# Transformer block: gated linear recurrence, differential attention, adaptive norm and convolutional FFN

A Trainium2 kernel in Tile, and a series of changes to it. Each change is traced through the code, then its result is given.

The kernel streams most of its weights through `Weights`: `dma_to` loads raw units, and `split_to` splits each into a high and a low float32r part, in list order, through four `w_hi` and four `w_lo` slots. Each product with a split weight is three matmuls (`mm3`) accumulated in a PSUM bank, which the Scalar or Vector engine then empties. The front part computes adaptive modulation, a convolution with gated recurrence, and a software-pipelined attention over 16 groups, four for each of four heads. The output part projects, normalises and runs a feed-forward network of 22 pieces, where `up` queues Vector and Scalar work as closures in `post`, `drain` pops them between matmuls, and `down` consumes `HH[c]` and `HL[c]`. Data dependences and the release of tile slots order the engines.

## The inputs

The reference program's inputs, by name, type and shape:

~~~text
x_prompt: float32 [1, 1024, 1024]
x_sample: float32 [8, 4, 1024]
cache_k: float32 [1, 40, 128, 4, 2, 64]
cache_v: float32 [1, 40, 128, 4, 128]
page_table: int32 [8, 4]
state_lru_conv: float32 [1, 8, 3, 512]
state_lru_h: float32 [1, 8, 512]
state_ffn_conv: float32 [1, 8, 2, 5632]
c_prompt: float32 [1, 1024]
c_sample: float32 [8, 1024]
g_norm1: float32 [1, 1024]
g_norm2: float32 [1, 1024]
w_ada: float32 [1, 1024, 6144]
b_ada: float32 [1, 6144]
w_in: float32 [1, 1024, 2560]
g_q: float32 [1, 64]
g_k: float32 [1, 64]
lam_q1: float32 [1, 64]
lam_k1: float32 [1, 64]
lam_q2: float32 [1, 64]
lam_k2: float32 [1, 64]
g_subln: float32 [1, 128]
w_out: float32 [1, 1024, 1024]
conv_lru_w: float32 [1, 4, 512]
conv_lru_b: float32 [1, 512]
w_rgate: float32 [1, 8, 64, 64]
b_rgate: float32 [1, 8, 64]
w_igate: float32 [1, 8, 64, 64]
b_igate: float32 [1, 8, 64]
lru_lambda: float32 [1, 512]
w_up: float32 [1, 1024, 5632]
conv_ffn_w: float32 [1, 3, 5632]
conv_ffn_b: float32 [1, 5632]
w_down: float32 [1, 2816, 1024]
~~~

## The kernel

This version passes the check below. Parts that the changes do not touch are left out, as marked.

~~~python
import math
import concourse.bass as bass
import concourse.tile as tile
from concourse import mybir
F32 = mybir.dt.float32
F32R = mybir.dt.float32r
BF16 = mybir.dt.bfloat16
I32 = mybir.dt.int32
AF = mybir.ActivationFunctionType
ALU = mybir.AluOpType
AX = mybir.AxisListType
PSUM = bass.MemoryType.PSUM
D = 1024
SEQ = 1024
NS = 8
DT = 4
SAMP = NS * DT
T = SEQ + SAMP
NK = D // 128
H = 4
LW = 512
FF = 2816
NFF = FF // 128
EPS = 1e-6
LAM0 = 0.8 - 0.6 * math.exp(0.0)
NEG = -1e30
TC = ((0, 384), (384, 384), (768, 288))
LP = 3 + SEQ + NS * 7
LO = LP - 3
LC = ((0, 360), (360, 360), (720, 360))
FP = 2 + SEQ + NS * 6
FO = FP - 2
RAW = 2
UPB = 4
class Weights:
    def __init__(self, nc, pool, units):
        self.nc, self.pool, self.units = nc, pool, units
        self.raw, self.parts = [], []
    def dma_to(self, n):
        while len(self.raw) < min(n, len(self.units)):
            t = self.pool.tile([128, 1024], F32, name="w_raw", tag="w_raw", bufs=RAW)
            self.nc.sync.dma_start(t, self.units[len(self.raw)])
            self.raw.append(t)
    def split_to(self, n):
        while len(self.parts) < min(n, len(self.units)):
            i = len(self.parts)
            self.dma_to(i + 1)
            hi = self.pool.tile([128, 1024], F32R, name="w_hi", tag="w_hi", bufs=4)
            lo = self.pool.tile([128, 1024], F32R, name="w_lo", tag="w_lo", bufs=4)
            self.nc.scalar.activation(hi, self.raw[i], AF.Copy)
            self.nc.gpsimd.tensor_sub(lo, self.raw[i], hi.bitcast(F32))
            self.parts.append((hi, lo))
            self.dma_to(i + 1 + RAW)
    def get(self, i, k=None):
        assert i < len(self.parts), i
        if k is None:
            return self.parts[i]
        return tuple(t.rearrange("p (k c) -> p k c", k=k) for t in self.parts[i])
def columns(t, start, step, n):
    return t[:, start:start + step * (n - 1) + 1:step]
def rsqrt_newton(eng, y, t, x):
    eng.tensor_scalar(y.bitcast(I32), x.bitcast(I32), -0.5, 1597463007.0, op0=ALU.mult, op1=ALU.add)
    for _ in range(3):
        eng.tensor_tensor(t, y, y, op=ALU.mult)
        eng.tensor_tensor(t, t, x, op=ALU.mult)
        eng.tensor_scalar(t, t, -0.5, 1.5, op0=ALU.mult, op1=ALU.add)
        eng.tensor_tensor(y, y, t, op=ALU.mult)
class Build:
    def __init__(self, tc, a):
        self.tc, self.a, self.nc = tc, a, tc.nc
        nc = tc.nc
        self.V, self.S, self.G, self.PE, self.SP = nc.vector, nc.scalar, nc.gpsimd, nc.tensor, nc.sync
    def pool(self, name, bufs=1, **kw):
        return self.tc.tile_pool(name=name, bufs=bufs, reuse_waits="tile", **kw)
    def mm3(self, out, lh, ll, rh, rl, first, last):
        self.PE.matmul(out, lh, rh, start=first, stop=False)
        self.PE.matmul(out, lh, rl, start=False, stop=False)
        self.PE.matmul(out, ll, rh, start=False, stop=last)
    def load(self, pool, name, shape, dt=F32):
        t = pool.tile(shape, dt, name=name)
        self.SP.dma_start(t, self.a[name])
        return t
    def run(self):
# ... lines 84 to 94 left out
        with self.pool("const") as cp, self.pool("weights") as wp, self.pool("acts") as ap_, \
# ... lines 96 to 98 left out
            self.ah = ap_.tile([128, NK, T], F32R, name="act_hi")
            self.al = ap_.tile([128, NK, T], F32R, name="act_lo")
            self.front()
            self.output()
    def front(self):
# ... lines 104 to 110 left out
        ones = self.ones = cp.tile([128, 128], F32, name="ones")
        V.memset(ones, 1.0)
        modT = cp.tile([128, 48, 9], F32, name="modT")
        M = modT.rearrange("p (e k z) s -> p e k z s", e=3, z=2)
# ... lines 115 to 119 left out
        def bank(name, tag, bufs):
            return ps.tile([128, 512], F32, name=name, tag=tag, bufs=bufs)
        xpp = pool("xp")
        xp = xpp.__enter__()
        xT = xp.tile([128, NK, T], F32, name="xT")
# ... lines 125 to 131 left out
        def ada_dma(n):
            while len(wada) < min(n, 24):
                t = ada.tile([128, 4, 512], F32, name="w_ada", tag="w_ada", bufs=3)
                SP.dma_start(t, a["w_ada"][len(wada) // 2, len(wada) % 2])
                wada.append(t)
# ... lines 137 to 139 left out
        csil = ada.tile([128, NK, 32], F32, name="csil")
        S.activation(csil, cT, AF.Silu)
        ms = bank("ms", "mm", 6)
        for k in range(NK):
            sq = xp.tile([128, T], F32, name="sq", tag="row", bufs=3)
# ... lines 145 to 149 left out
        r = xp.tile([128, 3, 16], F32, name="r")
# ... lines 151 to 154 left out
        def ada_mm(q):
            p = bank("ada_ps", "pg", 2)
            for k in range(NK):
                for j in range(4):
                    PE.matmul(p[32 * j:32 * j + 32, :128], csil[:, k], wada[2 * q + k // 4][:, k % 4, 128 * j:128 * j + 128],
                              start=(k == 0), stop=(k == NK - 1))
            ada_dma(2 * q + 5)
            m = ada.tile([128, 128], F32, name="ada_sb", tag="ada_sb", bufs=2)
            V.tensor_copy(m, p[:, :128])
            return m
        def ada_out(q, m):
            p = bank("ada_pt", "pg", 2)
            PE.transpose(p[:, :128], m, ident)
            V.tensor_tensor(modT[:, 4 * q:4 * q + 4, :], p[:, :128].rearrange("p (j s) -> p j s", j=4)[:, :, :9],
                            b_ada[:, 4 * q:4 * q + 4, None].to_broadcast([128, 4, 9]), op=ALU.add)
            e = q // 4
            if e != 1:
                k = 2 * (q % 4)
                sc = M[:, e, k:k + 2, 1]
                V.scalar_tensor_tensor(sc, sc, 1.0, gn[:, e // 2, k:k + 2, None].to_broadcast([128, 2, 9]),
                                       op0=ALU.add, op1=ALU.mult)
        rb = xp.tile([128, T], F32, name="rb")
        m = ada_mm(0)
        bc = [bank(f"bc{i}", "mm", 6) for i in range(3)]
        self.spread(xp, r[:, 1], T, bc, "dg")
        ada_out(0, m)
        for i in range(3):
            n = min(512, T - 512 * i)
            S.activation(rb[:, 512 * i:512 * i + n], bc[i][:, :n], AF.Copy)
        def u_chunk(k):
            t = xp.tile([128, T], F32, name="ut", tag="row", bufs=3)
            t3 = t[:, SEQ:].rearrange("p (s q) -> p s q", s=NS)
            A, B = self.SC1[:, k], self.SH1[:, k]
            V.scalar_tensor_tensor(t[:, :SEQ], xT[:, k, :SEQ], A[:, 0:1], rb[:, :SEQ], op0=ALU.mult, op1=ALU.mult)
            V.tensor_tensor(t3, xT[:, k, SEQ:].rearrange("p (s q) -> p s q", s=NS),
                            A[:, 1:, None].to_broadcast([128, NS, DT]), op=ALU.mult)
            V.tensor_tensor(t[:, SEQ:], t[:, SEQ:], rb[:, SEQ:], op=ALU.mult)
            V.tensor_tensor(t3, t3, B[:, 1:, None].to_broadcast([128, NS, DT]), op=ALU.add)
            S.activation(ah[:, k, :SEQ], t[:, :SEQ], AF.Identity, bias=B[:, 0:1])
            S.activation(ah[:, k, SEQ:], t[:, SEQ:], AF.Copy)
            V.scalar_tensor_tensor(al[:, k, :SEQ], t[:, :SEQ], B[:, 0:1], ah[:, k, :SEQ].bitcast(F32),
                                   op0=ALU.add, op1=ALU.subtract)
            V.tensor_tensor(al[:, k, SEQ:], t[:, SEQ:], ah[:, k, SEQ:].bitcast(F32), op=ALU.subtract)
        W.split_to(2)
        lx01 = [[bank(f"lx{m}{i}", "mm", 6) for i in range(3)] for m in range(2)]
        def lx_chunks(k):
            for m in range(2):
                hi, lo = W.get(m, NK)
                for i, (t0, tw) in enumerate(TC):
                    self.mm3(lx01[m][i][:, :tw], hi[:, k], lo[:, k], ah[:, k, t0:t0 + tw], al[:, k, t0:t0 + tw],
                             k == 0, k == NK - 1)
        for q in range(4):
            u_chunk(2 * q)
            u_chunk(2 * q + 1)
            if q < 3:
                m = ada_mm(q + 1)
                lx_chunks(2 * q)
                ada_out(q + 1, m)
                lx_chunks(2 * q + 1)
            else:
                lx_chunks(2 * q)
                lx_chunks(2 * q + 1)
        xpp.__exit__(None, None, None)
        self.ada_q = 4
        def ada_next():
            q = self.ada_q
            if q < 12:
                self.ada_q += 1
                m = ada_mm(q)
                return lambda: ada_out(q, m)
            return lambda: None
        lpp = pool("lru")
        lp = lpp.__enter__()
# ... lines 228 to 233 left out
        wg = lp.tile([128, 2, 4, 128], F32, name="wg", tag="gl", bufs=1)
        SP.dma_start(wg, a["w_gates"])
        wgh = ada.tile([128, 2, 4, 128], F32R, name="wgh")
        wgl = ada.tile([128, 2, 4, 128], F32R, name="wgl")
        lco = lp.tile([128, 4, 27], F32, name="lco")
        lho = lp.tile([128, 4, 9], F32, name="lho")
        def row(name, bufs):
            return lp.tile([128, LO], F32, name=name, tag=name, bufs=bufs)
        def proj(unit):
            hi, lo = W.get(unit, NK)
            b = [bank(f"pj{i}", "mm", 6) for i in range(3)]
            for i, (t0, tw) in enumerate(TC):
                for k in range(NK):
                    self.mm3(b[i][:, :tw], hi[:, k], lo[:, k], ah[:, k, t0:t0 + tw], al[:, k, t0:t0 + tw],
                             k == 0, k == NK - 1)
            return b
        X, XC, XH, XL, T1, T2 = {}, {}, {}, {}, {}, {}
        def evac(m, b):
            x = X[m] = lp.tile([128, LP], F32, name="lx", tag="lx", bufs=2)
            xs = x[:, 3 + SEQ:].rearrange("p (s q) -> p s q", s=NS)
            G.memset(x[:, 0:3], 0.0)
            G.tensor_copy(xs[:, :, 0:3], lcs[:, m])
            S.activation(x[:, 3:387], b[0][:, :384], AF.Copy)
            S.activation(x[:, 387:771], b[1][:, :384], AF.Copy)
            S.activation(x[:, 771:1027], b[2][:, :256], AF.Copy)
            S.activation(xs[:, :, 3:7], b[2][:, 256:288].rearrange("p (s q) -> p s q", s=NS), AF.Copy)
            G.tensor_copy(lco[:, m, 0:3], x[:, SEQ:SEQ + 3])
            G.tensor_copy(lco[:, m, 3:].rearrange("p (s q) -> p s q", s=NS), xs[:, :, 4:7])
        def conv(m):
            x, xc = X[m], row("xc", 2)
            XC[m] = xc
            S.activation(xc, x[:, 0:LO], AF.Identity, scale=cw[:, m, 0:1], bias=cb[:, m:m + 1])
            for j in range(1, 4):
                V.scalar_tensor_tensor(xc, x[:, j:j + LO], cw[:, m, j:j + 1], xc, op0=ALU.mult, op1=ALU.add)
        def conv_b(m):
            xc = XC[m]
            XH[m] = lp.tile([128, LO], F32R, name="xh", tag="xh", bufs=1)
            XL[m] = lp.tile([128, LO], F32R, name="xl", tag="xl", bufs=1)
            S.activation(XH[m], xc, AF.Copy)
            V.tensor_tensor(XL[m], xc, XH[m].bitcast(F32), op=ALU.subtract)
        def gates(m):
            T1[m], T2[m] = row("t1", 1), row("t2", 3)
            for gi in range(2):
                dst = (T1, T2)[gi][m]
                for c0, cn in LC:
                    p = bank("pg", "pg", 2)
                    self.mm3(p[:, :cn], wgh[:, gi, m], wgl[:, gi, m], XH[m][:, c0:c0 + cn], XL[m][:, c0:c0 + cn],
                             True, True)
                    S.activation(dst[:, c0:c0 + cn], p[:, :cn], AF.Tanh, scale=0.5, bias=hb[:, gi, m:m + 1])
        def chain(m):
            th, t2, xc = T1[m], T2[m], XC[m]
            E, R = row("e", 1), row("rt", 1)
            S.activation(E, th, AF.Exp, scale=sp[:, 1, m:m + 1], bias=sp[:, 1, m:m + 1])
            S.activation(th, th, AF.Tanh, scale=sp[:, 0, m:m + 1], bias=sp[:, 0, m:m + 1])
            V.tensor_scalar(E, E, 0.5, 0.5, op0=ALU.mult, op1=ALU.add)
            V.scalar_tensor_tensor(R, th, 1.0, E, op0=ALU.add, op1=ALU.mult)
            V.scalar_tensor_tensor(E, R, 2.0, E, op0=ALU.subtract, op1=ALU.mult)
            S.activation(R, th, AF.Sqrt)
            V.scalar_tensor_tensor(t2, t2, 1.0, xc, op0=ALU.add, op1=ALU.mult)
            V.scalar_tensor_tensor(xc, th, 1.0, E, op0=ALU.subtract, op1=ALU.mult)
            V.scalar_tensor_tensor(t2, t2, -1.0, E, op0=ALU.mult, op1=ALU.mult)
            V.tensor_tensor(t2, t2, R, op=ALU.mult)
            av, gv = columns(xc, SEQ + 3, 7, NS), columns(t2, SEQ + 3, 7, NS)
            t = lp.tile([128, NS], F32, name="t0", tag="t0", bufs=2)
            V.tensor_tensor(t, av, h0[:, m], op=ALU.mult)
            V.tensor_tensor(gv, gv, t, op=ALU.add)
            V.memset(av, 0.0)
            V.tensor_tensor_scan(t2, xc, t2, 0.0, op0=ALU.mult, op1=ALU.add)
            G.tensor_copy(lho[:, m, 0:1], t2[:, SEQ - 1:SEQ])
            G.tensor_copy(lho[:, m, 1:], columns(t2, SEQ + 6, 7, NS))
        GL = {}
        def gelu(m, b, pl, tag, bufs):
            GL[m] = pl.tile([128, T], F32, name="gl", tag=tag, bufs=bufs)
            for i, (t0, tw) in enumerate(TC):
                S.activation(GL[m][:, t0:t0 + tw], b[i][:, :tw], AF.Gelu_apprx_tanh)
        def lru_out(m, hp, hs):
            V.tensor_tensor(GL[m][:, :SEQ], GL[m][:, :SEQ], hp, op=ALU.mult)
            gv = GL[m][:, SEQ:].rearrange("p (s q) -> p s q", s=NS)
            for s, h in hs:
                V.tensor_tensor(gv[:, s], gv[:, s], h, op=ALU.mult)
            SP.dma_start(a["scr_l"][m], GL[m])
        def samples(t):
            s7 = t[:, SEQ + 3:SEQ + 52].rearrange("p (s q) -> p s q", q=7)
            return [(slice(0, 7), s7[:, :, 0:4]), (slice(7, 8), t[:, None, SEQ + 52:SEQ + 56])]
        sp = lp.tile([128, 2, 4], F32, name="sp")
        e = lp.tile([128, 4, 4], F32, name="sp_e")
        hb = lp.tile([128, 2, 4], F32, name="hb")
        def softplus():
            e1, e2, e3, s = (e[:, i] for i in range(4))
            V.tensor_scalar(hb, bg, 0.5, None, op0=ALU.mult)
            V.tensor_scalar(e1, lamb, -1.0, None, op0=ALU.mult)
            V.tensor_tensor(e2, e1, lamb, op=ALU.min)
            S.activation(e2, e2, AF.Exp)
            V.tensor_scalar(e1, e1, 0.0, None, op0=ALU.max)
            V.tensor_scalar(e3, e2, 2.0, None, op0=ALU.add)
            V.reciprocal(e3, e3)
            V.tensor_tensor(e2, e2, e3, op=ALU.mult)
            V.tensor_tensor(e3, e2, e2, op=ALU.mult)
            V.tensor_scalar(s, e3, 2.0 / 17, 2.0 / 15, op0=ALU.mult, op1=ALU.add)
            for n in (13, 11, 9, 7, 5, 3, 1):
                V.tensor_tensor(s, s, e3, op=ALU.mult)
                V.tensor_scalar(s, s, 2.0 / n, None, op0=ALU.add)
            V.tensor_tensor(s, s, e2, op=ALU.mult)
            V.tensor_tensor(s, s, e1, op=ALU.add)
            V.tensor_scalar(sp[:, 0], s, 2.0, None, op0=ALU.mult)
            V.tensor_scalar(sp[:, 1], s, -4.0, None, op0=ALU.mult)
        S.activation(wgh, wg, AF.Copy)
        V.tensor_tensor(wgl, wg, wgh.bitcast(F32), op=ALU.subtract)
        W.split_to(4)
        evac(0, lx01[0])
        conv(0)
        conv_b(0)
        softplus()
        evac(1, lx01[1])
        conv(1)
        o = ada_next()
        b2 = proj(2)
        o()
        o = ada_next()
        gates(0)
        conv_b(1)
        o()
        W.split_to(5)
        chain(0)
        evac(2, b2)
        b3 = proj(3)
        conv(2)
        W.split_to(6)
        o = ada_next()
        gates(1)
        conv_b(2)
        o()
        chain(1)
        evac(3, b3)
        b = proj(4)
        gelu(0, b, lp, "gl", 1)
        W.split_to(7)
        o = ada_next()
        gates(2)
        o()
        lru_out(0, T2[0][:, :SEQ], samples(T2[0]))
        conv(3)
        conv_b(3)
        o = ada_next()
        b = proj(5)
        o()
        gelu(1, b, lp, "gl", 1)
        W.split_to(8)
        lru_out(1, T2[1][:, :SEQ], samples(T2[1]))
        chain(2)
# ... lines 384 to 397 left out
        self.qsT = sq_.tile([128, H, SAMP], F32, name="qsT")
        self.ksT = sq_.tile([128, H, SAMP], F32, name="ksT")
        self.vsn = sq_.tile([SAMP, 512], F32, name="vsn")
        lam = self.lam = cp.tile([128, 1], F32, name="lam_")
        lamt = sq_.tile([128, 3, 64], F32, name="lamt")
        vpp = pool("v", side="right")
        vp = vpp.__enter__()
        vh = [vp.tile([128, 8, 256], F32R, name=f"vh{b}") for b in range(2)]
        vl = [vp.tile([128, 8, 256], F32R, name=f"vl{b}") for b in range(2)]
        stage = lambda name: vp.tile([128, 2, 256], F32, name=name, tag="stage", bufs=3)
# ... lines 408 to 414 left out
        def project_half(p, x, i, unit, half):
            hi, lo = W.get(unit + half, 4)
            n = min(128, T - 128 * i)
            s = slice(128 * i, 128 * i + n)
            for k in range(4):
                kk = 4 * half + k
                self.mm3(p[:n, x], ah[:, kk, s], al[:, kk, s], hi[:, k], lo[:, k], kk == 0, kk == NK - 1)
        def two(b):
            return b.rearrange("p (x c) -> p x c", x=2)
        def v_block(bl, hook):
# ... lines 425 to 440 left out
            S.activation(self.vsn[:, bl * 256:(bl + 1) * 256], p[:SAMP, 0], AF.Copy)
        v_block(0, lambda pr: (chain(3), SP.dma_start(a["scr_h"], T2[3])) if pr == 1 else
                (W.split_to(11) if pr == 2 else None))
        SP.dma_start(a["v_s_o"][:, 0:256], self.vsn[:, 0:256])
        lpp.__exit__(None, None, None)
        SP.dma_start(a["lru_conv_o"], lco)
        SP.dma_start(a["lru_h_o"], lho)
        v_block(1, lambda pr: W.split_to(13) if pr == 2 else None)
        SP.dma_start(a["v_s_o"][:, 256:], self.vsn[:, 256:])
        app = pool("att")
        p = app.__enter__()
        gqk = self.load(p, "g_qk", [128, 2, 64])
        cs = self.load(p, "rope", [128, 9, 2, 16])
        idb = p.tile([128, 128], BF16, name="idb")
        mkb = p.tile([128, 128], BF16, name="mkb")
        mk = stage("mk").rearrange("p x c -> p (x c)")[:, :128]
        SP.dma_start(mk, a["maskT"])
        G.tensor_copy(idb, ident)
        G.tensor_copy(mkb, mk)
        g64 = "p x (g d) -> p (x g) d"
        def normed(b, X, n, st):
            S.activation(st, b, AF.Copy)
            sq = stage("qk_sq")[:n, :X]
            S.activation(sq, st, AF.Square)
            ms = p.tile([128, 3, 8], F32, name="qk_ms", tag="qk_ms", bufs=2)
            ms, y, t = (ms[:n, j, :4 * X] for j in range(3))
            V.tensor_reduce(ms, sq.rearrange(g64, d=64), axis=AX.X, op=ALU.add)
            G.tensor_scalar(ms, ms, 1.0 / 64, EPS, op0=ALU.mult, op1=ALU.add)
            rsqrt_newton(G, y, t, ms)
            return y
        def normed_b(y, i0, X, n, st):
            V.tensor_tensor(st.rearrange(g64, d=64), st.rearrange(g64, d=64), y[:, :, None].to_broadcast([n, 4 * X, 64]),
                            op=ALU.mult)
            for x in range(X):
                s4 = st[:, x].rearrange("p (z c d) -> p z c d", z=2, d=64)
                G.tensor_tensor(s4, s4, gqk[:n, :, None, :].to_broadcast([n, 2, 2, 64]), op=ALU.mult)
            rt = p.tile([128, 2, 2, 4, 16], F32, name="rp", tag="rp", bufs=1)[:n, :, :X]
            q16 = st.rearrange("p x (g d) -> p x g d", d=64)[:, :, :, 0:16]
            def tab(z, a0, a1):
                return cs[:n, i0:i0 + X, z, None, a0:a1].to_broadcast([n, X, 4, a1 - a0])
            G.tensor_tensor(rt[:, 0], q16, tab(0, 0, 16), op=ALU.mult)
            G.tensor_tensor(rt[:, 1, :, :, 0:8], q16[:, :, :, 8:16], tab(1, 0, 8), op=ALU.mult)
            G.tensor_tensor(rt[:, 1, :, :, 8:16], q16[:, :, :, 0:8], tab(1, 8, 16), op=ALU.mult)
            G.tensor_tensor(q16, rt[:, 0], rt[:, 1], op=ALU.add)
        PS, ST, QA, KA, KL, Y = {}, {}, {}, {}, {}, {}
        qbank = [lambda: bank("qk_ps", "mm", 6)]
        tbank = [lambda: bank("qk_pt", "mm", 6)]
        def qk_mm(g, piece):
            h, pr = divmod(g, 4)
            if piece == 0:
                PS[g] = two(qbank[0]())
            project_half(PS[g], piece // 2, 2 * pr + piece // 2, 11 + 2 * h, piece % 2)
        def qk_norm(g):
            h, pr = divmod(g, 4)
            st = ST[g] = stage("qk_st")
            Y[g] = normed(PS.pop(g), 2, 128, st)
        def qk_norm_b(g):
            h, pr = divmod(g, 4)
            st = ST[g]
            normed_b(Y.pop(g), 2 * pr, 2, 128, st)
            SP.dma_start(a["k_o"][pr][:, :, h * 128:(h + 1) * 128], st[:, :, 128:])
        def qk_T(g):
            st = ST.pop(g)
            b = two(tbank[0]())
            for x in range(2):
                for z in range(2):
                    PE.transpose(b[:, z, x * 128:(x + 1) * 128], st[:, x, z * 128:(z + 1) * 128], ident)
            qa = QA[g] = p.tile([128, 2, 256], F32R, name="QA", tag="QA", bufs=2)
            ka = KA[g] = p.tile([128, 2, 256], F32R, name="KA", tag="KA", bufs=5)
            kl = KL[g] = p.tile([128, 256], F32R, name="KL", tag="KL", bufs=5)
            for c in range(2):
                me, ot = slice(64 * c, 64 * c + 64), slice(64 - 64 * c, 128 - 64 * c)
                S.activation(qa[me, c], b[me, 0], AF.Copy, scale=0.125)
                S.activation(ka[me, c], b[me, 1], AF.Copy)
                V.scalar_tensor_tensor(qa[ot, c], b[me, 0], 0.125, qa[me, c].bitcast(F32),
                                       op0=ALU.mult, op1=ALU.subtract)
                V.tensor_tensor(kl[me], b[me, 1], ka[me, c].bitcast(F32), op=ALU.subtract)
                S.activation(ka[ot, c], b[me, 1], AF.Copy)
        for g in range(2):
            for i in range(4):
                qk_mm(g, i)
            qk_norm(g)
            if g == 0:
                qk_norm_b(0)
        W.split_to(15)
        qk_T(0)
        psp.__exit__(None, None, None)
        psp = pool("ps_b", space=PSUM)
        ps = psp.__enter__()
        qbank[0] = lambda: ps.tile([128, 512], F32, name="qk_ps", tag="qkv", bufs=1)
        tbank[0] = lambda: ps.tile([128, 512], F32, name="qk_pt", tag="pt", bufs=2)
        EX, PD, PT, PO = {}, {}, {}, {}
        def score(g, x, c):
            h, pr = divmod(g, 4)
            n = (2 * pr + x + 1) * 128
            b = ps.tile([128, 1024], F32, name="s_ps", tag="s", bufs=2)
            me = slice(64 * c, 64 * c + 64)
            q = QA[g][:, c, x * 128:(x + 1) * 128]
            for kp in range(pr + 1):
                w = min(256, n - kp * 256)
                o = b[:, kp * 256:kp * 256 + w]
                last = kp == pr
                PE.matmul(o, q, KA[4 * h + kp][:, c, :w], start=True, stop=False, skip_group_check=True)
                PE.matmul(o, q[me], KL[4 * h + kp][me, :w], start=False, stop=not last, skip_group_check=True)
            PE.matmul(b[:, n - 128:n], idb, mkb, start=False, stop=True, skip_group_check=True)
            if c == 0:
                EX[g, x, "l"] = p.tile([128, 4], F32, name="ls", tag="ls", bufs=4)
            l = EX[g, x, "l"]
            V.tensor_reduce(l[:, c:c + 1], b[:, :n], axis=AX.X, op=ALU.max, negate=True)
            e = EX[g, x, c] = p.tile([128, 1024], F32, name="p_e", tag=f"p_e{c}", bufs=4 if c == 0 else 2)
            S.activation(e[:, :n], b[:, :n], AF.Exp, bias=l[:, c:c + 1], accum_out=l[:, 2 + c:3 + c])
        def combine(g, x):
            h, pr = divmod(g, 4)
            n = (2 * pr + x + 1) * 128
            l, p0, p1 = EX.pop((g, x, "l")), EX.pop((g, x, 0)), EX.pop((g, x, 1))
            V.reciprocal(l[:, 2:4], l[:, 2:4])
            V.tensor_tensor(l[:, 3:4], l[:, 3:4], lam, op=ALU.mult)
            S.activation(p1[:, :n], p1[:, :n], AF.Copy, scale=l[:, 3:4])
            V.scalar_tensor_tensor(p0[:, :n], p0[:, :n], l[:, 2:3], p1[:, :n], op0=ALU.mult, op1=ALU.subtract)
            PD[g, x] = p0
        def pv_T(g, b):
            last = b == g % 4
            t = ps.tile([128, 512], F32, name="p_pt", tag="pt", bufs=2)
# ... lines 564 to 568 left out
            th = p.tile([128, 512], F32R, name="pTh", tag="pTh", bufs=2)
            tl = p.tile([128, 512], F32R, name="pTl", tag="pTl", bufs=2)
# ... lines 571 to 573 left out
        def pv(g, b):
            h, pr = divmod(g, 4)
            last = b == pr
            if b == 0:
                PO[g] = ps.tile([128, 256], F32, name="pv_ps", tag="pv", bufs=1)
# ... lines 579 to 586 left out
            if last:
                ot = p.tile([128, 256], F32, name="oT", tag="oT", bufs=1)
                S.activation(ot, PO.pop(g), AF.Copy)
                S.dma_start(a["scr_o"][h][:, pr * 256:(pr + 1) * 256], ot)
        def lg_piece(i, half):
# ... lines 592 to 598 left out
            if half:
                t = p.tile([128, 384], F32, name="gl3", tag="gl3", bufs=1)
                S.activation(t[:, :tw], b[:, :tw], AF.Gelu_apprx_tanh)
                S.dma_start(a["scr_l"][3][:, t0:t0 + tw], t[:, :tw])
        NG = 4 * H
        for g in range(NG):
            h, pr = divmod(g, 4)
            if g + 2 < NG:
                fill = [lambda i=i: qk_mm(g + 2, i) for i in range(4)]
            elif g + 2 == NG:
                fill = [lambda i=i: lg_piece(i // 2, i % 2) for i in range(4)]
            else:
# ... lines 611 to 613 left out
            Ps = [lambda b=b: pv(g - 1, b) for b in range(nT)]
            def pop(l):
                if l:
                    l.pop(0)()
            if pr == 2:
                b = ps.tile([128, 1024], F32, name="ss_ps", tag="s", bufs=2)
                for hf in range(2):
                    project_half(two(b[:, :512]), 0, 8, 11 + 2 * h, hf)
                W.split_to((17, 19, 21, 23)[h])
                ss = stage("qk_ss")
                ys = normed(b[:SAMP, None, :256], 1, SAMP, ss[:SAMP, 0:1])
            score(g, 0, 0)
            score(g, 0, 1)
            if g + 1 < NG:
                qk_norm_b(g + 1)
            pop(fill)
            pop(Ts)
            score(g, 1, 0)
            pop(fill)
            pop(Ts)
            pop(Ps)
            if pr == 2:
                normed_b(ys, 8, 1, SAMP, ss[:SAMP, 0:1])
                SP.dma_start(a["k_s_o"][:, h * 128:(h + 1) * 128], ss[:SAMP, 0, 128:])
            score(g, 1, 1)
            combine(g, 0)
            pop(fill)
            pop(Ts)
            pop(Ps)
            if g + 1 < NG:
                qk_T(g + 1)
            pop(fill)
            pop(Ts)
            pop(Ps)
            combine(g, 1)
            pop(Ps)
            if pr == 2:
                b = two(tbank[0]())
                for z in range(2):
                    PE.transpose(b[:, z, :SAMP], ss[:SAMP, 0, z * 128:(z + 1) * 128], ident[:SAMP, :SAMP])
                S.activation(self.qsT[:, h], b[:, 0, :SAMP], AF.Copy, scale=0.125)
                S.activation(self.ksT[:, h], b[:, 1, :SAMP], AF.Copy)
            if g + 2 < NG:
                qk_norm(g + 2)
# ... lines 658 to 670 left out
    def spread(self, pl, r, n, banks, tag, width=512):
        for t in range((n + 127) // 128):
            w = min(128, n - 128 * t)
            d = pl.tile([128, 128], F32, name=tag, tag=tag, bufs=2)
            self.V.tensor_scalar(d[:w, :w], self.ident[:w, :w], r[:w, t:t + 1], None, op0=ALU.mult)
            b, o = divmod(128 * t, width)
            self.PE.matmul(banks[b][:, o:o + w], self.ones[:w], d[:w, :w], start=True, stop=True,
                           skip_group_check=True)
    def sample_attention(self, p, pp):
# ... lines 680 to 688 left out
        idx = p.tile([128, 32], I32, name="idx")
        G.tensor_scalar(idx, pti, 128.0, None, op0=ALU.mult)
        G.tensor_tensor(idx, idx, iota.to_broadcast([128, 32]), op=ALU.add)
        qblk = p.tile([128, NS, H, 32], F32, name="qblk")
# ... lines 693 to 698 left out
        crow = p.tile([128, 1], F32, name="crow")
        V.scalar_tensor_tensor(crow, rowc[:, 1:2], self.lam, rowc[:, 0:1], op0=ALU.mult, op1=ALU.add)
        pages = {}
        def gather(i):
# ... lines 703 to 705 left out
            t = pages[i] = p.tile([128, 4, 512], F32, name="page", tag="page", bufs=2)
# ... lines 707 to 709 left out
        def bank(name):
            return pp.tile([128, 512], F32, name=name, tag="sa", bufs=2)
# ... lines 712 to 716 left out
        for g in range(2):
# ... lines 718 to 727 left out
            e = p.tile([128, 544], F32, name="sa_e", tag="sa_e", bufs=1)
            mx = p.tile([128, 4], F32, name="sa_mx", tag="sa_mx", bufs=2)
# ... lines 730 to 739 left out
            dm = p.tile([128, 64], F32, name="sa_d", tag="sa_d", bufs=1)
# ... lines 741 to 747 left out
            pts = p.tile([128, 5, 64], F32, name="sa_pts", tag="sa_pts", bufs=1)
# ... lines 749 to 760 left out
            o = p.tile([128, 128], F32, name="sa_o", tag="sa_o", bufs=1)
# ... lines 762 to 767 left out
            sq = p.tile([128, 128], F32, name="sa_sq", tag="sa_sq", bufs=1)
            ms = p.tile([128, 4], F32, name="sa_ms", tag="sa_mx", bufs=2)
# ... lines 770 to 777 left out
            ot = p.tile([128, H, 16], F32, name="sa_ot", tag="sa_ot", bufs=1)
# ... lines 779 to 783 left out
    def output(self):
# ... lines 785 to 787 left out
        x2 = xpp.__enter__().tile([128, NK, T], F32, name="x2")
        def accumulate(b, m, i, gt, prev, pl):
            t0, tw = TC[i]
            w = min(tw, SEQ - t0)
            V.scalar_tensor_tensor(x2[:, m, t0:t0 + w], b[:, :w], gt[:, m, 0:1], prev[:, :w], op0=ALU.mult, op1=ALU.add)
            if tw > w:
                t = pl.tile([128, SAMP], F32, name="acc_s", tag="acc_s", bufs=2)
                V.tensor_tensor(t.rearrange("p (s q) -> p s q", s=NS), b[:, w:tw].rearrange("p (s q) -> p s q", s=NS),
                                gt[:, m, 1:, None].to_broadcast([128, NS, DT]), op=ALU.mult)
                V.tensor_tensor(x2[:, m, SEQ:], t, prev[:, w:tw], op=ALU.add)
        with pool("wo") as p, pool("ps_c", space=PSUM) as pp:
            gsubT = p.tile([128, 1], F32, name="gsubT")
            cat = {}
            def wo_load(i, src):
                t0, tw = TC[i]
                cat[i] = p.tile([128, 4, 384], F32, name="cat", tag="cat", bufs=1)
                SP.dma_start(cat[i][:, :, :tw], a[src][:, :, t0:t0 + tw].rearrange("m p t -> p m t"))
            def lru_cat(i):
# ... lines 806 to 809 left out
                hs = p.tile([128, 384], F32, name="hs3", tag="xres", bufs=3)
# ... lines 811 to 821 left out
            def att_cat_a(i):
# ... lines 823 to 825 left out
                sq = p.tile([128, 4, 384], F32, name="o_sq", tag="o_sq", bufs=1)
                S.activation(sq[:, :, :w], cat[i][:, :, :w], AF.Square)
                nt = w // 128
                b = pp.tile([128, 512], F32, name="o_ms", tag="ms", bufs=1)
# ... lines 830 to 833 left out
                r = p.tile([128, 3, 12], F32, name="o_r", tag="o_r", bufs=1)
# ... lines 835 to 841 left out
            def att_cat_b(i, r, h):
# ... lines 843 to 845 left out
                b = pp.tile([128, 512], F32, name="o_bc", tag="bc", bufs=1)
# ... lines 847 to 850 left out
            def groups(i, mg, u0, k0, prev, after=None):
                t0, tw = TC[i]
                bs = [pp.tile([128, 512], F32, name="wo_ps", tag="wo", bufs=4) for _ in range(4)]
# ... lines 854 to 864 left out
            def residual(i):
                t0, tw = TC[i]
                def get(m):
                    t = p.tile([128, 384], F32, name="xres", tag="xres", bufs=3)
                    SP.dma_start(t[:, :tw], a["xT"][m][:, t0:t0 + tw])
                    return t
                return get
# ... lines 872 to 885 left out
            def norm2(i):
                t0, tw = TC[i]
                b = pp.tile([128, 512], F32, name="n2_ms", tag="ms", bufs=1)
# ... lines 889 to 893 left out
                r = p.tile([128, 3, 4], F32, name="n2_r", tag="n2_r", bufs=1)
# ... lines 895 to 899 left out
                bc = pp.tile([128, 512], F32, name="n2_bc", tag="bc", bufs=1)
                self.spread(p, r[:, 1], tw, [bc], "dg")
                return bc
            def u2(i, bc):
                t0, tw = TC[i]
                w = min(tw, SEQ - t0)
                A, B = self.SC2, self.SH2
                for k in range(NK):
                    t = p.tile([128, 384], F32, name="u2t", tag="u2t", bufs=2)
# ... lines 909 to 913 left out
                if tw > w:
                    t = p.tile([128, NK, SAMP], F32, name="u2s", tag="u2s", bufs=1)
# ... lines 916 to 923 left out
            def squares(i, mg):
                t0, tw = TC[i]
                for m in range(4 * mg, 4 * mg + 4):
                    if m == 0:
                        acc[i] = p.tile([128, 384], F32, name="n2_acc", tag="n2_acc", bufs=2)
                        S.activation(acc[i][:, :tw], x2[:, m, t0:t0 + tw], AF.Square)
                    else:
                        q = p.tile([128, 384], F32, name="n2_sq", tag="n2_sq", bufs=2)
                        S.activation(q[:, :tw], x2[:, m, t0:t0 + tw], AF.Square)
                        G.tensor_tensor(acc[i][:, :tw], acc[i][:, :tw], q[:, :tw], op=ALU.add)
            for i in range(3):
# ... lines 935 to 941 left out
                if i < 2:
                    r = att_cat_a(i + 1)
                    for h in range(H):
                        att_cat_b(i + 1, r, h)
                groups(i, 1, 24, 0, prev, step if i < 2 else lambda k: W.split_to(29 + k))
                squares(i, 1)
                if i < 2:
# ... lines 949 to 951 left out
        with pool("ffn") as p, pool("ps_d", space=PSUM) as pp:
# ... lines 953 to 955 left out
            fo = p.tile([128, 2 * NFF, 18], F32, name="fo")
            HH, HL, post = {}, {}, []
            def drain(n):
                while n and post:
                    post.pop(0)()
                    n -= 1
            def up_mm(ci, tcs, b):
                hi, lo = W.get(self.ffn_unit["u", ci], NK)
                for i in tcs:
                    t0, tw = TC[i]
                    for k in range(NK):
                        self.mm3(b[i][:, :tw], hi[:, k], lo[:, k], ah[:, k, t0:t0 + tw], al[:, k, t0:t0 + tw],
                                 k == 0, k == NK - 1)
            def up_post(ci, b, Y):
                x = p.tile([128, FP], F32, name="fx", tag="fx", bufs=2)
                xs = x[:, 2 + SEQ:].rearrange("p (s q) -> p s q", s=NS)
                G.memset(x[:, 0:2], 0.0)
                G.tensor_copy(xs[:, :, 0:2], fst[:, ci])
                S.activation(x[:, 2:386], b[0][:, :384], AF.Copy)
                S.activation(x[:, 386:770], b[1][:, :384], AF.Copy)
                S.activation(x[:, 770:1026], b[2][:, :256], AF.Copy)
                S.activation(xs[:, :, 2:6], b[2][:, 256:288].rearrange("p (s q) -> p s q", s=NS), AF.Copy)
                G.tensor_copy(fo[:, ci, 0:2], x[:, SEQ:SEQ + 2])
                G.tensor_copy(fo[:, ci, 2:].rearrange("p (s q) -> p s q", s=NS), xs[:, :, 4:6])
                y = p.tile([128, FO], F32, name="fy", tag="fy", bufs=3)
                Y.append(y)
                S.activation(y, x[:, 0:FO], AF.Identity, scale=fw[:, ci, 0:1], bias=fb[:, ci:ci + 1])
                for j in range(1, 3):
                    post.append(lambda j=j: V.scalar_tensor_tensor(y, x[:, j:j + FO], fw[:, ci, j:j + 1], y,
                                                                   op0=ALU.mult, op1=ALU.add))
            def product(c, Y):
                g, v = Y
                def smp(y):
                    return (y[:, SEQ + 2:SEQ + 44].rearrange("p (s q) -> p s q", q=6)[:, :, 0:4],
                            y[:, SEQ + 44:SEQ + 48])
                def mul():
                    S.activation(g, g, AF.Silu)
                    hp = p.tile([128, T], F32, name="fh", tag="fh", bufs=1)
                    V.tensor_tensor(hp[:, :SEQ], g[:, :SEQ], v[:, :SEQ], op=ALU.mult)
                    (g7, g1), (v7, v1) = smp(g), smp(v)
                    V.tensor_tensor(hp[:, SEQ:SEQ + 28].rearrange("p (s q) -> p s q", q=4), g7, v7, op=ALU.mult)
                    V.tensor_tensor(hp[:, SEQ + 28:], g1, v1, op=ALU.mult)
                    HH[c] = p.tile([128, T], F32R, name="hh", tag="hh", bufs=3)
                    HL[c] = p.tile([128, T], F32R, name="hl", tag="hl", bufs=3)
                    S.activation(HH[c], hp, AF.Copy)
                    post.insert(0, lambda: V.tensor_tensor(HL[c], hp, HH[c].bitcast(F32), op=ALU.subtract))
                post.append(mul)
            def up(c, first=False):
                Y = []
                if first:
                    b = [[pp.tile([128, 512], F32, name="up", tag=("up", "dn")[z], bufs=4) for _ in range(3)]
                         for z in range(2)]
                    for tcs in ((0, 1), (2,)):
                        for z in range(2):
                            up_mm(2 * c + z, tcs, b[z])
                    W.split_to(self.ffn_unit["u", 2 * c + 1] + 3)
                    for z in range(2):
                        up_post(2 * c + z, b[z], Y)
                else:
                    for z in range(2):
                        b = [pp.tile([128, 512], F32, name="up", tag="up", bufs=UPB) for _ in range(3)]
                        for i in range(3):
                            up_mm(2 * c + z, (i,), b)
                            if i == 0:
                                W.split_to(self.ffn_unit["u", 2 * c + z] + 4)
                            drain(2)
                        up_post(2 * c + z, b, Y)
                product(c, Y)
            def down(cs, last):
                us = [W.get(self.ffn_unit["d", c]) for c in cs]
                n = 0
                for m in range(NK):
                    for i, (t0, tw) in enumerate(TC):
                        b = pp.tile([128, 512], F32, name="dn", tag="dn", bufs=8 - UPB)
                        for j, c in enumerate(cs):
                            s = slice(128 * m, 128 * m + 128)
                            self.mm3(b[:, :tw], us[j][0][:, s], us[j][1][:, s], HH[c][:, t0:t0 + tw], HL[c][:, t0:t0 + tw],
                                     j == 0, j == len(cs) - 1)
                        accumulate(b, m, i, self.GT2, x2[:, m, t0:t0 + tw], p)
                        n += 1
                        if n % 5 == 0:
                            drain(1)
                    if last:
                        SP.dma_start(a["yT"][m], x2[:, m])
                        if n == 6:
                            W.split_to(self.ffn_unit["d", cs[0]] + 4)
                W.split_to(self.ffn_unit["d", cs[-1]] + 3)
            up(0, True)
            up(1)
            drain(99)
            nb = NFF // 2
            for b in range(nb):
                if b + 1 < nb:
                    up(2 * b + 2)
                down((2 * b, 2 * b + 1), b == nb - 1)
                if b + 1 < nb:
                    up(2 * b + 3)
                drain(99)
            SP.dma_start(a["ffn_conv_o"], fo)
        xpp.__exit__(None, None, None)
        self.sqp.__exit__(None, None, None)
def kernel(**inputs):
# ... lines 1058 to 1060 left out
    def c(x):
        return np.ascontiguousarray(x)
    def feat(x):
        n = x.shape[-1] // 128
        y = x.reshape(x.shape[:-1] + (n, 128))
        return c(np.moveaxis(y, (-1, -2), (0, 1)))
# ... lines 1067 to 1071 left out
    def cols(w, c0, n):
        return w[:, :, c0:c0 + n].transpose(1, 0, 2)
# ... lines 1074 to 1093 left out
    def ff_order(x):
        y = x.reshape(x.shape[:-1] + (2, NFF, 128))
        y = np.moveaxis(y, (-1, -2, -3), (0, 1, 2))
        return c(y.reshape((128, 2 * NFF) + x.shape[:-1]))
    pos = np.concatenate([np.arange(SEQ), np.tile(512 + np.arange(DT), NS)]).astype(f32)
# ... lines 1099 to 1144 left out
    args = {k: nc.dram_tensor(k, v.shape, mybir.dt.from_np(v.dtype), kind="ExternalInput").ap() for k, v in ins.items()}
    for k, v in outs.items():
        kind = "ExternalOutput"
        t = nc.dram_tensor(k, (8, 128, 512) if k in ("k_o", "v_o") else v, F32, kind=kind).ap()
        args[k] = t.rearrange("(r x) p c -> r p x c", x=2) if k in ("k_o", "v_o") else t
    for k in ("scr_l", "scr_o"):
        args[k] = nc.dram_tensor(k, (4, 128, T), F32, kind="Internal").ap()
    args["scr_h"] = nc.dram_tensor("scr_h", (128, LO), F32, kind="Internal").ap()
# ... lines 1153 to 1156 left out
    def states(o, n, w):
        q = o.transpose(2, 1, 0).reshape(-1, n * 128)
        return c(q[:w].reshape(1, 1, w, -1)), c(q[w:].reshape(1, NS, w, -1))
# ... lines 1160 to 1169 left out
~~~

## The check

Each version is built for the chip and then run in the instruction-level simulator with its race detector on. The run must end, and the outputs must be finite and agree with the reference within bounds. A version can fail by a data race (a PSUM bank conflict among them), a semaphore race, a deadlock, NaN or inf, wrong values, a read of memory that it has not written, or a refusal by the build. The simulator fills memory that was never written with NaN and refuses most reads of bytes that still belong to an earlier tile. Tile gives a tile its slot at its first write; tiles of one tag take their slots in the order in which the code first writes them, while other ready work may be reordered; a deadlock over slots is found when the kernel is built.

## Change 1, to the kernel above

~~~diff
--- before.py
+++ after.py
@@ -956,9 +956,8 @@
             fo = p.tile([128, 2 * NFF, 18], F32, name="fo")
             HH, HL, post = {}, {}, []
             def drain(n):
-                while n and post:
+                for _ in range(min(n, len(post))):
                     post.pop(0)()
-                    n -= 1
             def up_mm(ci, tcs, b):
                 hi, lo = W.get(self.ffn_unit["u", ci], NK)
                 for i in tcs:
~~~

`drain` now fixes its number of pops at entry as the smaller of `n` and the current length of `post`, in place of testing both before each pop. Two things are to be checked: whether every `HL[c]`, including `HL[21]`, is written ahead of the `down` matmuls that read it, and whether the closures that `mul` inserts into `post` run in an order that suits the `hh` and `hl` slots.

`mul` writes `HH[c]` and then calls `post.insert(0, ...)` with the closure that holds the write of `HL[c]`. `up(21)` starts with `post` empty, queues two convolution steps, drains them in the first `drain(2)` of its second half, and queues two more steps and `mul`: three closures. `drain(99)` takes `min(99, 3)`, runs both steps and `mul`, and returns with the inserted closure still queued. `HL[1]`, `HL[3]` and so on to `HL[19]` are left over in the same way, but the first `drain(2)` of the next `up` pops them ahead of `down`.

With `b == 10` no `up` follows. `down((20, 21), True)` goes straight to `mm3`, whose second matmul reads `HL[21]`, and its first `drain(1)` comes at `n == 5`. Five output tiles therefore read a tile that has no write before them, while the three `hl` slots hold earlier pieces.

Insertion at index 0 keeps first writes of `hh` and `hl` in the order of `c`, so the rotation of slots is sound. The kernel reads bytes of `hl` that still belong to an earlier tile, and a chip would multiply by them too.

Verdict: it reads memory that it has not written, or goes out of bounds.

Result: the version read memory that it had not written, or went out of bounds.

~~~text
RuntimeError: Attempt to read data for sbuf tensor hl_14162 (id: 1189) accessed memory that's potentially conflicting with
  - hl_13260 (line 998, 
~~~

## Change 2, to the kernel above

~~~diff
--- before.py
+++ after.py
@@ -31,7 +31,6 @@
 FP = 2 + SEQ + NS * 6
 FO = FP - 2
 RAW = 2
-UPB = 4
 class Weights:
     def __init__(self, nc, pool, units):
         self.nc, self.pool, self.units = nc, pool, units
@@ -457,19 +456,15 @@
         SP.dma_start(mk, a["maskT"])
         G.tensor_copy(idb, ident)
         G.tensor_copy(mkb, mk)
-        g64 = "p x (g d) -> p (x g) d"
-        def normed(b, X, n, st):
-            S.activation(st, b, AF.Copy)
-            sq = stage("qk_sq")[:n, :X]
-            S.activation(sq, st, AF.Square)
+        def normed(b, i0, X, n, st):
+            S.activation(st, b, AF.Square)
             ms = p.tile([128, 3, 8], F32, name="qk_ms", tag="qk_ms", bufs=2)
             ms, y, t = (ms[:n, j, :4 * X] for j in range(3))
-            V.tensor_reduce(ms, sq.rearrange(g64, d=64), axis=AX.X, op=ALU.add)
+            g64 = "p x (g d) -> p (x g) d"
+            V.tensor_reduce(ms, st.rearrange(g64, d=64), axis=AX.X, op=ALU.add)
             G.tensor_scalar(ms, ms, 1.0 / 64, EPS, op0=ALU.mult, op1=ALU.add)
             rsqrt_newton(G, y, t, ms)
-            return y
-        def normed_b(y, i0, X, n, st):
-            V.tensor_tensor(st.rearrange(g64, d=64), st.rearrange(g64, d=64), y[:, :, None].to_broadcast([n, 4 * X, 64]),
+            V.tensor_tensor(st.rearrange(g64, d=64), b.rearrange(g64, d=64), y[:, :, None].to_broadcast([n, 4 * X, 64]),
                             op=ALU.mult)
             for x in range(X):
                 s4 = st[:, x].rearrange("p (z c d) -> p z c d", z=2, d=64)
@@ -482,7 +477,7 @@
             G.tensor_tensor(rt[:, 1, :, :, 0:8], q16[:, :, :, 8:16], tab(1, 0, 8), op=ALU.mult)
             G.tensor_tensor(rt[:, 1, :, :, 8:16], q16[:, :, :, 0:8], tab(1, 8, 16), op=ALU.mult)
             G.tensor_tensor(q16, rt[:, 0], rt[:, 1], op=ALU.add)
-        PS, ST, QA, KA, KL, Y = {}, {}, {}, {}, {}, {}
+        PS, ST, QA, KA, KL = {}, {}, {}, {}, {}
         qbank = [lambda: bank("qk_ps", "mm", 6)]
         tbank = [lambda: bank("qk_pt", "mm", 6)]
         def qk_mm(g, piece):
@@ -493,12 +488,8 @@
         def qk_norm(g):
             h, pr = divmod(g, 4)
             st = ST[g] = stage("qk_st")
-            Y[g] = normed(PS.pop(g), 2, 128, st)
-        def qk_norm_b(g):
-            h, pr = divmod(g, 4)
-            st = ST[g]
-            normed_b(Y.pop(g), 2 * pr, 2, 128, st)
-            SP.dma_start(a["k_o"][pr][:, :, h * 128:(h + 1) * 128], st[:, :, 128:])
+            normed(PS.pop(g), 2 * pr, 2, 128, st)
+            G.dma_start(a["k_o"][pr][:, :, h * 128:(h + 1) * 128], st[:, :, 128:])
         def qk_T(g):
             st = ST.pop(g)
             b = two(tbank[0]())
@@ -520,8 +511,6 @@
             for i in range(4):
                 qk_mm(g, i)
             qk_norm(g)
-            if g == 0:
-                qk_norm_b(0)
         W.split_to(15)
         qk_T(0)
         psp.__exit__(None, None, None)
@@ -619,22 +608,20 @@
                 b = ps.tile([128, 1024], F32, name="ss_ps", tag="s", bufs=2)
                 for hf in range(2):
                     project_half(two(b[:, :512]), 0, 8, 11 + 2 * h, hf)
+                ss = stage("qk_ss")
+                S.activation(ss[:SAMP, 1], b[:SAMP, :256], AF.Copy)
                 W.split_to((17, 19, 21, 23)[h])
-                ss = stage("qk_ss")
-                ys = normed(b[:SAMP, None, :256], 1, SAMP, ss[:SAMP, 0:1])
             score(g, 0, 0)
             score(g, 0, 1)
-            if g + 1 < NG:
-                qk_norm_b(g + 1)
+            if pr == 2:
+                normed(ss[:SAMP, 1:2], 8, 1, SAMP, ss[:SAMP, 0:1])
+                G.dma_start(a["k_s_o"][:, h * 128:(h + 1) * 128], ss[:SAMP, 0, 128:])
             pop(fill)
             pop(Ts)
             score(g, 1, 0)
             pop(fill)
             pop(Ts)
             pop(Ps)
-            if pr == 2:
-                normed_b(ys, 8, 1, SAMP, ss[:SAMP, 0:1])
-                SP.dma_start(a["k_s_o"][:, h * 128:(h + 1) * 128], ss[:SAMP, 0, 128:])
             score(g, 1, 1)
             combine(g, 0)
             pop(fill)
@@ -1003,30 +990,28 @@
             def up(c, first=False):
                 Y = []
                 if first:
-                    b = [[pp.tile([128, 512], F32, name="up", tag=("up", "dn")[z], bufs=4) for _ in range(3)]
-                         for z in range(2)]
+                    b = [[pp.tile([128, 512], F32, name="up", tag="up", bufs=6) for _ in range(3)] for _ in range(2)]
                     for tcs in ((0, 1), (2,)):
                         for z in range(2):
                             up_mm(2 * c + z, tcs, b[z])
-                    W.split_to(self.ffn_unit["u", 2 * c + 1] + 3)
                     for z in range(2):
                         up_post(2 * c + z, b[z], Y)
+                    W.split_to(self.ffn_unit["u", 2 * c + 1] + 3)
                 else:
                     for z in range(2):
-                        b = [pp.tile([128, 512], F32, name="up", tag="up", bufs=UPB) for _ in range(3)]
+                        b = [pp.tile([128, 512], F32, name="up", tag="up", bufs=6) for _ in range(3)]
                         for i in range(3):
                             up_mm(2 * c + z, (i,), b)
-                            if i == 0:
-                                W.split_to(self.ffn_unit["u", 2 * c + z] + 4)
                             drain(2)
                         up_post(2 * c + z, b, Y)
+                        W.split_to(self.ffn_unit["u", 2 * c + z] + 3)
                 product(c, Y)
             def down(cs, last):
                 us = [W.get(self.ffn_unit["d", c]) for c in cs]
                 n = 0
                 for m in range(NK):
                     for i, (t0, tw) in enumerate(TC):
-                        b = pp.tile([128, 512], F32, name="dn", tag="dn", bufs=8 - UPB)
+                        b = pp.tile([128, 512], F32, name="dn", tag="dn", bufs=2)
                         for j, c in enumerate(cs):
                             s = slice(128 * m, 128 * m + 128)
                             self.mm3(b[:, :tw], us[j][0][:, s], us[j][1][:, s], HH[c][:, t0:t0 + tw], HL[c][:, t0:t0 + tw],
~~~

The change folds `normed_b` into `normed`, which squares into `st` and rereads `b`, moves the key stores to `G`, gives `up` six PSUM banks and `dn` two, and shifts several `W.split_to` calls. Two things are to be checked: whether `b` keeps its unscaled values until `normed` multiplies them, and whether each `W.get` finds its unit split without a circular wait on the `w_hi` and `w_lo` slots.

`normed` squares `b` into `st`, reduces `st`, and then `V.tensor_tensor` overwrites `st` from `b` and `y`; none of these writes `b`. In the main loop `b` is a `qkv` bank with one slot. The next `qk_mm` with piece 0 writes a new tile, so its first matmul waits until the multiply has released the bank, and the multiply needs no later matmul. For samples `b` is the copy `ss[:SAMP, 1:2]`, while the result goes to `ss[:SAMP, 0:1]`.

`split_to` goes by index through four slots, the kernel above passes with them, and units stand in order of first use. Call the pair of one `up` u and u+1. The call after the first half splits through u+2 and the call after the second through u+3, the pair asked for next. `down` ends by splitting two past its second unit. Units u+2 and u+3 take the slots of u-2 and u-1, whose matmuls were issued earlier, so no split waits on its own reader. The call with `(17, 19, 21, 23)[h]` still follows the last matmuls on the two units whose slots it takes. Six `up` and two `dn` banks make eight.

Verdict: it passes the check.

Result: the version passed the check.

## Change 3, on top of change 2

~~~diff
--- before.py
+++ after.py
@@ -1018,12 +1018,10 @@
                                      j == 0, j == len(cs) - 1)
                         accumulate(b, m, i, self.GT2, x2[:, m, t0:t0 + tw], p)
                         n += 1
-                        if n % 5 == 0:
+                        if n % 3 == 0:
                             drain(1)
                     if last:
                         SP.dma_start(a["yT"][m], x2[:, m])
-                        if n == 6:
-                            W.split_to(self.ffn_unit["d", cs[0]] + 4)
                 W.split_to(self.ffn_unit["d", cs[-1]] + 3)
             up(0, True)
             up(1)
~~~

In `down`, `drain(1)` now runs after every third output tile instead of every fifth, and the `W.split_to` call at `n == 6` in the last block is removed. Two things are to be checked: whether every unit that `W.get` takes is split without that call, and whether closures drained earlier find free `hh`, `hl` and `fh` slots while `down` still reads `HH[c]` and `HL[c]`.

The deleted call stood under `if last:`, after `us = [W.get(self.ffn_unit["d", c]) for c in cs]` had taken the units of pieces 20 and 21. `get` asserts `i < len(self.parts)`, so both are split when the last `down` starts. What follows there is matmuls, `accumulate`, stores and the closing `W.split_to`, and after it the store of `ffn_conv_o`; no later `get` needed the call. In the other ten blocks it never ran.

Each `down((2b, 2b+1))` before the last is entered with three closures in `post`: two steps of the second half and `mul` of piece 2b+2. Its 24 output tiles now give eight calls of `drain(1)`: the steps run at `n` 3 and 6, `mul` at 9, and the inserted write of `HL[2b+2]` at 12. The other calls find an empty list.

`hh` and `hl` have three slots. Pieces 2b and 2b+1 hold two, and piece 2b+2 takes the third, last read in the preceding `down`, or fresh for b = 0. The one `fh` tile of piece 2b+1 had its last read when `drain(99)` emptied `post`. Nothing written early overlaps a tile still being read.

Verdict: it passes the check.

Result: the version passed the check.

## Change 4, to the kernel above

~~~diff
--- before.py
+++ after.py
@@ -1033,12 +1033,10 @@
                                      j == 0, j == len(cs) - 1)
                         accumulate(b, m, i, self.GT2, x2[:, m, t0:t0 + tw], p)
                         n += 1
-                        if n % 5 == 0:
+                        if n % 3 == 0:
                             drain(1)
                     if last:
                         SP.dma_start(a["yT"][m], x2[:, m])
-                        if n == 6:
-                            W.split_to(self.ffn_unit["d", cs[0]] + 4)
                 W.split_to(self.ffn_unit["d", cs[-1]] + 3)
             up(0, True)
             up(1)
~~~

The change makes `down` call `drain(1)` at every third value of `n` rather than every fifth and deletes the last block's `W.split_to` at `n == 6`. Two things are to be checked: whether the `mul` closures popped inside `down` write only `HH` and `HL` tiles whose three slots allow it, and whether the remaining `W.split_to` calls cover every unit passed to `W.get`.

`post` is empty after every `drain(99)`, because the `while` loop also pops what `mul` inserts. `up(2b+2)` then queues two convolution steps, pops them in the first `drain(2)` of its second half, and queues two more plus `mul`. `down((2b, 2b+1))` thus meets three closures, and its 24 tiles offer eight pops: steps at `n` 3 and 6, `mul` at 9, the write of `HL[2b+2]` at 12.

The matmuls of this `down` read pieces 2b and 2b+1 of `HH` and `HL`. Piece 2b+2 is the third live tile of three, and its slot came from piece 2b-1, whose last readers belong to the previous block, or was free at b = 0. `HL[2b+3]` follows after `down`, in `drain(99)`, so both inputs of the next `down` are written ahead of it. The last block has nothing queued.

The deleted `W.split_to` sat inside `if last:` at the end of `m == 1`. By then `us` held both units of pieces 20 and 21, taken under the assertion in `get`, and the code after that point has no `get`. The calls in `up`, at the end of `down` and ahead of the network, which feed every earlier `get`, are unchanged.

Verdict: it passes the check.

Result: the version passed the check.

## Change 5, on top of change 3

~~~diff
--- before.py
+++ after.py
@@ -176,6 +176,7 @@
         m = ada_mm(0)
         bc = [bank(f"bc{i}", "mm", 6) for i in range(3)]
         self.spread(xp, r[:, 1], T, bc, "dg")
+        ada_dma(1)
         ada_out(0, m)
         for i in range(3):
             n = min(512, T - 512 * i)
@@ -207,10 +208,12 @@
             u_chunk(2 * q + 1)
             if q < 3:
                 m = ada_mm(q + 1)
+                ada_dma(q + 2)
                 lx_chunks(2 * q)
                 ada_out(q + 1, m)
                 lx_chunks(2 * q + 1)
             else:
+                ada_dma(q + 2)
                 lx_chunks(2 * q)
                 lx_chunks(2 * q + 1)
         xpp.__exit__(None, None, None)
@@ -220,6 +223,8 @@
             if q < 12:
                 self.ada_q += 1
                 m = ada_mm(q)
+                if q + 2 < 12:
+                    ada_dma(q + 2)
                 return lambda: ada_out(q, m)
             return lambda: None
         lpp = pool("lru")
@@ -236,6 +241,7 @@
         wgl = ada.tile([128, 2, 4, 128], F32R, name="wgl")
         lco = lp.tile([128, 4, 27], F32, name="lco")
         lho = lp.tile([128, 4, 9], F32, name="lho")
+        ada_dma(5)
         def row(name, bufs):
             return lp.tile([128, LO], F32, name=name, tag=name, bufs=bufs)
         def proj(unit):
@@ -264,8 +270,6 @@
             S.activation(xc, x[:, 0:LO], AF.Identity, scale=cw[:, m, 0:1], bias=cb[:, m:m + 1])
             for j in range(1, 4):
                 V.scalar_tensor_tensor(xc, x[:, j:j + LO], cw[:, m, j:j + 1], xc, op0=ALU.mult, op1=ALU.add)
-        def conv_b(m):
-            xc = XC[m]
             XH[m] = lp.tile([128, LO], F32R, name="xh", tag="xh", bufs=1)
             XL[m] = lp.tile([128, LO], F32R, name="xl", tag="xl", bufs=1)
             S.activation(XH[m], xc, AF.Copy)
@@ -341,7 +345,6 @@
         W.split_to(4)
         evac(0, lx01[0])
         conv(0)
-        conv_b(0)
         softplus()
         evac(1, lx01[1])
         conv(1)
@@ -350,7 +353,6 @@
         o()
         o = ada_next()
         gates(0)
-        conv_b(1)
         o()
         W.split_to(5)
         chain(0)
@@ -360,7 +362,6 @@
         W.split_to(6)
         o = ada_next()
         gates(1)
-        conv_b(2)
         o()
         chain(1)
         evac(3, b3)
@@ -372,7 +373,6 @@
         o()
         lru_out(0, T2[0][:, :SEQ], samples(T2[0]))
         conv(3)
-        conv_b(3)
         o = ada_next()
         b = proj(5)
         o()
@@ -943,9 +943,8 @@
             fo = p.tile([128, 2 * NFF, 18], F32, name="fo")
             HH, HL, post = {}, {}, []
             def drain(n):
-                while n and post:
+                for _ in range(min(n, len(post))):
                     post.pop(0)()
-                    n -= 1
             def up_mm(ci, tcs, b):
                 hi, lo = W.get(self.ffn_unit["u", ci], NK)
                 for i in tcs:
~~~

The change adds several `ada_dma` calls, folds `conv_b` into `conv`, and makes `drain` fix its number of pops at entry. Two things are to be checked: whether the single `xh` and `xl` slots can pass from `XH[m]` and `XL[m]` to their successors when `conv(m + 1)` precedes `gates(m)`, and whether each `HL[c]` is written before the `down` that reads it, the last block included.

`xh` and `xl` have one slot each, and `conv` now writes both. `conv(0)` fills them, and `conv(1)` comes before `gates(0)`, whose matmuls read `XH[0]`. `S.activation(XH[m], xc, AF.Copy)` for m = 1 therefore waits for `gates(0)`, and the Vector subtraction into `XL[1]` waits for that activation.

Next in the code's order on the Vector queue, which the Trainium skill's PSUM page calls strict FIFO, is `V.tensor_copy(m, p[:, :128])` of `ada_mm(4)`. The transpose in `ada_out(4)` needs that copy, and behind it in the Tensor engine's program order stand `ada_mm(5)` and `gates(0)`. `XH[0]` is never released: the circle is closed. `w_ada` stops with it. The added `ada_dma` calls load nothing, since `ada_dma(2 * q + 5)` is always ahead, but `ada_mm(5)` asks for `wada[13]` while `wada[10]`, `wada[11]` and `wada[12]` hold the three slots, and `wada[10]` awaits that same `ada_mm(5)`.

`drain` holds a second fault: `drain(99)` stops at three closures and leaves the write of `HL[21]` queued until `n == 3` of the last `down`. That shows only when the program runs, and the build meets the slot circle first.

Verdict: it deadlocks.

Result: the version deadlocked.

~~~text
DeadlockException: Deadlock detected!
Tile w_ada_908 (needed by I-909, InstDMACopy from kernel.py::134) is waiting for a slot of tag 'w_ada' (without tag= or offset=, a tile's tag is its name) of pool 'ada' (bufs=3); all of that tag's slots are held by w_ada_557, w_ada_791, w_ada_793.
Tile xh_754 (needed by I-756, InstActivation from kernel.py::275) is waiting for a slot of tag 'xh' (without tag= or offset=, a tile's tag is its name) of pool 'lru' (bufs=1); all of that tag's slots are held by xh_708.
If the tiles on a line above must be live at the same time, raise bufs= for their tag or give some of them another tag.
  line 1135, in kernel: with tile.TileContext(nc) as tc:
~~~
